# A change to a kernel

A Trainium2 kernel in raw Bass. Each change is traced through the code before it is run; then its result is given, and at the end why.

## The inputs

From the reference program:

~~~python
D_MODEL = 1024
BATCH = 1
SEQ = 1024
DEPTH = 1
DEC_BATCH = 8
DEC_SEQ = 8
PAST_LEN = 2048
PAGE_SIZE = 128
HEAD_DIM = 64
N_RWKV_HEADS = 8
RWKV_WIDTH = N_RWKV_HEADS * HEAD_DIM
N_Q_HEADS = 8
N_KV_HEADS = 2
GROUP = N_Q_HEADS // N_KV_HEADS
ATT_WIDTH = N_Q_HEADS * HEAD_DIM
KV_WIDTH = N_KV_HEADS * HEAD_DIM
MIX_WIDTH = RWKV_WIDTH + ATT_WIDTH
DECAY_LORA = 64
AAA_LORA = 64
GATE_LORA = 128
RWKV_COLS = 3 * RWKV_WIDTH + DECAY_LORA + AAA_LORA + GATE_LORA
IN_COLS = RWKV_COLS + ATT_WIDTH + 2 * KV_WIDTH
RWKV_SPLITS = (RWKV_WIDTH, 2 * RWKV_WIDTH, 3 * RWKV_WIDTH,
               3 * RWKV_WIDTH + DECAY_LORA, 3 * RWKV_WIDTH + DECAY_LORA + AAA_LORA)
WINDOW = 128
ROPE_THETA = 500000.0
ROPE_DIM = HEAD_DIM // 4
D_FF = 2816
N_ADA = 9
NORM_EPS = 1e-5
LNX_EPS = 64e-5
NEG_INF = -1e30
kernel_name = 'hymba_rwkv7_swa_sink_macaron_adaln_step'
~~~

The reference program's inputs, by name, type and shape:

~~~text
x_prompt: float32 [1, 1024, 1024]
x_sample: float32 [8, 8, 1024]
c_prompt: float32 [1, 1024]
c_sample: float32 [8, 1024]
state_wkv: float32 [1, 8, 8, 64, 64]
state_shift: float32 [1, 8, 1792]
cache_k: float32 [1, 8, 128, 2, 64]
cache_v: float32 [1, 8, 128, 2, 64]
w_ada: float32 [1, 1024, 9216]
b_ada: float32 [1, 9216]
norm_ffn1: float32 [1, 1024]
ffn1_w_gu: float32 [1, 1024, 5632]
ffn1_w_down: float32 [1, 2816, 1024]
norm_mix: float32 [1, 1024]
w_in: float32 [1, 1024, 2560]
mu_shift: float32 [1, 1792]
rwkv_w0: float32 [1, 512]
rwkv_w2: float32 [1, 64, 512]
rwkv_a0: float32 [1, 512]
rwkv_a2: float32 [1, 64, 512]
rwkv_g2: float32 [1, 128, 512]
rwkv_k_k: float32 [1, 512]
rwkv_k_a: float32 [1, 512]
rwkv_r_k: float32 [1, 8, 64]
ln_x_w: float32 [1, 512]
ln_x_b: float32 [1, 512]
attn_sinks: float32 [1, 8]
w_out: float32 [1, 1024, 1024]
norm_ffn2: float32 [1, 1024]
ffn2_w_gu: float32 [1, 1024, 5632]
ffn2_w_down: float32 [1, 2816, 1024]
norm_final: float32 [1024]
~~~

## The kernel

This version passes the check below. Parts that the changes do not touch are left out, as marked.

~~~python
from contextlib import ExitStack
import numpy as np
import concourse.bass as bass
from concourse import mybir
F32 = mybir.dt.float32
F32R = mybir.dt.float32r
ALU = mybir.AluOpType
ACT = mybir.ActivationFunctionType
AX = mybir.AxisListType
P = 128
D = 1024
KD = D // P
NP_TOK = 1024
NSEQ = 8
TSEQ = 8
NS_TOK = NSEQ * TSEQ
T = NP_TOK + NS_TOK
D_FF = 2816
N_ADA = 9
HD = 64
RW = 512
PAIRS = RW // P
# ... lines 23 to 29 left out
NT = len(TILES)
# ... lines 31 to 36 left out
    at, out = 0, {}
# ... lines 38 to 43 left out
BASE = 16512
KB = 1024
TB = T * 4
CONST_AT = BASE
X_AT = BASE + 17 * KB
HH_AT = X_AT + KD * TB
HL_AT = HH_AT + KD * TB
WT_AT = HL_AT + KD * TB
# ... lines 52 to 60 left out
def make_constants():
    p = np.arange(P)
    blk = (p[:, None] // HD) == (p[None, :] // HD)
    lo, lc = p % HD, np.arange(HD)
# ... lines 65 to 73 left out
    before, upto = lo[:, None] < lc[None, :], lo[:, None] <= lc[None, :]
# ... lines 75 to 119 left out
class Core:
    def __init__(self, nc, dram, ctx):
        self.nc, self.dram, self.ctx = nc, dram, ctx
        self.phase_sems = []
        self.banks = [ctx.enter_context(nc.psum_tensor(f"banks{i}", [P, 2, 512], F32)) for i in range(4)]
        self.psum = [self.banks[i // 2][:, i % 2] for i in range(8)]
        self.const = self.at("const", CONST_AT, [P, NCONST])
        o = up32(CONST_AT + 4 * NCONST)
        self.mods = self.at("mods", o, [P, N_ADA * KD, 9])
        o = up32(o + 4 * N_ADA * KD * 9)
        self.par1 = self.at("par1", o, [P, N1])
        o = up32(o + 4 * N1)
        self.par2 = self.at("par2", o, [P, N2])
        o = up32(o + 4 * N2)
        self.p_end = self.at("p_end", o, [P, PAIRS, NP_TOK // HD + NSEQ])
        o = up32(o + 4 * PAIRS * (NP_TOK // HD + NSEQ))
        rest = self.at("rest", o, [P, UC + PAIRS])
        self.one_mu, self.one_ka = rest[:, 0:UC], rest[:, UC:]
        o = up32(o + 4 * (UC + PAIRS))
        self.cT = self.at("cT", o, [P, KD, 32])
        self.mod_rows = self.at("mod_rows", o + 1024, [P, 2 * P])
        assert o + 2048 <= X_AT, o + 2048 - X_AT
        self.x = self.at("x", X_AT, [P, KD, T])
        self.hh = self.at("hh", HH_AT, [P, KD, T], F32R)
        self.hl = self.at("hl", HL_AT, [P, KD, T], F32R)
        self.au = self.at("au", R1_AT + 2 * PAIRS * TB, [P, 10 + UC, T])
        self.aa, self.u = self.au[:, 0:PAIRS], self.au[:, 10:]
        self.shift_rows = self.at("shift_rows", KEPT_AT, [P, P])
        self.last_rows = self.at("last_rows", KEPT_AT + 512, [P, P])
        self.prev = self.at("prev", KEPT_AT + 1024, [P, NSEQ * UC])
        self.last = self.at("last", KEPT_AT + 1536, [P, 9, UC])
        self.edge = self.at("edge", KEPT_AT + 2048, [P, UC, 2])
        self.kk_rows = self.at("kk_rows", KEPT_AT + 2176, [P, TW_U])
        self.k_rows = self.at("k_rows", KEPT_AT + 3712, [P, P])
        small = self.at("att_small", KEPT_AT + 4224, [P, 56])
        self.mx, self.neg_mx, self.sums, self.es = ([small[:, 16 * j + 4 * i:16 * j + 4 * i + 4] for j in range(2)] for i in range(4))
        self.sink_p, self.sink_row = small[:, 32:40], small[0:1, 40:48]
        self.sink_s, self.sink4 = small[:, 48:52], small[0:4, 52:54]
        self.qkv = self.at("qkv", QKV_AT, [P, 6, T])
    def at(self, name, off, shape, dt=F32):
        assert off % 4 == 0 and off + 4 * int(np.prod(shape[1:])) <= END, name
        return self.nc.alloc_sbuf_tensor_at(name, shape, dt, offset=off)
# ... lines 162 to 164 left out
    def sem(self, name):
        sem = self.nc.alloc_semaphore(name)
        self.phase_sems.append(sem)
        return sem
# ... lines 169 to 176 left out
    def mod(self, i, k, s0=0, n=1):
        return self.mods[:, i * KD + k, s0:s0 + n]
# ... lines 179 to 182 left out
class Ada:
    def __init__(self, k, name, buffers, bank):
        self.k, self.bank = k, k.psum[bank]
        self.buffers = [k.at(f"{name}{j}", at, [P, 2, D]) for j, at in enumerate(buffers)]
        self.loaded = [k.sem(f"{name}_loaded{j}") for j in range(len(buffers))]
        self.used, self.rows, self.turned, self.added = (k.sem(f"{name}_{n}") for n in ("used", "rows", "turned", "added"))
        self.sems = (*self.loaded, self.used, self.rows, self.turned, self.added)
        self.view = k.dram["w_ada"][0].rearrange("(q k p) (i n) -> q p i k n", p=P, k=2, n=D)
# ... lines 191 to 197 left out
    def product(self, pe, q, b, count):
        pe.wait_ge(self.loaded[b], 16 * count)
        for h in range(2):
            for j in range(4):
                ins = pe.matmul(self.bank[32 * j:32 * j + 32, 0:256], self.k.cT[:, 2 * q + h, :],
                                self.buffers[b][:, h, 256 * j:256 * j + 256], start=(q == 0 and h == 0),
                                stop=(q == 3 and h == 1))
        ins.then_inc(self.used, 1)
# ... lines 206 to 210 left out
    def copy(self, dve, n):
        dve.wait_ge(self.used, 4 * n + 4)
        dve.tensor_copy(self.k.mod_rows[:], self.bank[:, 0:256]).then_inc(self.rows, 1)
    def add(self, dve, n, i, out):
        k = self.k
        at = slice(KD * i, KD * i + KD) if isinstance(i, int) else bass.ds(KD * i, KD)
        dve.wait_ge(self.turned, n + 1)
        dve.tensor_tensor(k.mods[:, at, :].rearrange("p (j h) s -> p j h s", h=2),
                          out.rearrange("p (h j s) -> p j h s", h=2, j=4)[:, :, :, 0:9],
                          k.par1[:, at].rearrange("p (j h) -> p j h", h=2).unsqueeze(3).broadcast_to([P, 4, 2, 9]),
                          ALU.add).then_inc(self.added, 1)
        dve.drain()
    def add_half(self, dve, half, out):
# ... lines 224 to 231 left out
        ins.then_inc(self.added, 1)
# ... lines 233 to 241 left out
class Norm:
    def __init__(self, k, name, i_shift, bank, sq_at, t_at, root_at, order=None):
        self.k, self.i_shift, self.split = k, i_shift, order is not None
        self.order = order or [(t, c) for t in range(NT) for c in range(KD)]
        self.bank = k.psum[bank:bank + NT]
        self.sq = [k.at(f"{name}_sq{j}", sq_at + 4 * SLOT * j, [P, KD // 2, TW]) for j in range(2)]
        self.t = [k.at(f"{name}_t{j}", t_at + SLOT * j, [P, TW]) for j in range(4)]
        self.ts = k.at(f"{name}_ts", t_at + 4 * SLOT, [P, KD, NS_TOK])
        self.root = [k.at(f"{name}_root{t}", root_at + 384 * t, [P, TW // 4]) for t in range(NT)]
        (self.sq_done, self.sq_used, self.root_done, self.inv_done, self.spread_mm, self.t_done, self.hi_done,
         self.lo_even, self.lo_odd, self.samples_done) = (
            k.sem(f"{name}_{n}") for n in ("sq_done", "sq_used", "root_done", "inv_done", "spread_mm", "t_done",
                                           "hi_done", "lo_even", "lo_odd", "samples_done"))
# ... lines 255 to 259 left out
    def squares(self, act, t, j, after=None):
# ... lines 261 to 320 left out
    def low(self, dve, t, c, done):
        a, n = self.spans(t)
        dve.wait_ge(self.hi_done, self.pos(t, c) + 1)
        dve.scalar_tensor_tensor(self.k.hl[:, c, a:a + n], self.t[c % 4][:, 0:n], self.k.mod(self.i_shift, c),
                                 self.k.hh[:, c, a:a + n].bitcast(F32), ALU.add, ALU.subtract).then_inc(done, 1)
    def odd_lows(self, pool, t, chunks=range(KD)):
        a, n = self.spans(t)
        for c in chunks[1::2]:
            pool.wait_ge(self.hi_done, self.pos(t, c) + 1)
            pool.tensor_tensor(self.k.hl[:, c, a:a + n], self.t[c % 4][:, 0:n], self.k.hh[:, c, a:a + n].bitcast(F32),
                               ALU.subtract).then_inc(self.lo_odd, 1)
    def highs(self, act, t, root_next, chunks=range(KD)):
        a, n = self.spans(t)
        for c in chunks:
            act.wait_ge(self.t_done, self.pos(t, c) + 1)
            x = self.t[c % 4][:, 0:n]
            ins = act.activation(self.k.hh[:, c, a:a + n], x, ACT.Identity, bias=self.k.mod(self.i_shift, c))
            if c % 2:
                ins = act.activation(x, x, ACT.Identity, bias=self.k.mod(self.i_shift, c))
# ... lines 340 to 342 left out
    def samples(self, dve):
# ... lines 344 to 347 left out
        dve.tensor_tensor(self.ts[:], k.x[:, :, NP_TOK:T],
# ... lines 349 to 352 left out
        dve.tensor_tensor(ts4, ts4, over(self.i_shift), ALU.add)
        dve.drain()
        dve.tensor_copy(k.hh[:, :, NP_TOK:T], self.ts[:])
        dve.drain()
        dve.tensor_tensor(k.hl[:, :, NP_TOK:T], self.ts[:], k.hh[:, :, NP_TOK:T].bitcast(F32), ALU.subtract
# ... lines 358 to 382 left out
        self.scaled(dve, t, t + 1 < NT)
    def pe(self, pe):
        for t in range(NT):
# ... lines 386 to 397 stand in the diff
    np_ = min(n, NP_TOK - a)
    if isinstance(c, int):
        x, gate = k.x[:, c, :], k.mods[:, i_gate * KD + c, :]
# ... lines 401 to 403 left out
    ins = dve.scalar_tensor_tensor(x[:, a:a + np_], bank[:, 0:np_], gate[:, 0:1], x[:, a:a + np_], ALU.mult, ALU.add)
    if np_ < n:
        ins = dve.tensor_tensor(per_seq(scratch), per_seq(bank[:, np_:n]), over_tokens(gate[:, 1:9]), ALU.mult)
        dve.drain()
        dve.tensor_tensor(x[:, NP_TOK:T], x[:, NP_TOK:T], scratch, ALU.add)
    return ins
class Inputs:
    NX = NP_TOK // P + 1
    def __init__(self, k, norm, ada):
        self.k, self.norm, self.ada, self.turned = k, norm, ada, k.psum[7][:, 256:512]
        self.x_in = [k.at(f"x_in{j}", WT_AT + 24 * KB + 4096 * j, [P, D]) for j in range(self.NX)]
        self.rows1 = k.at("rows1", WT_AT + 60 * KB, [P, P])
        self.rows2 = k.at("rows2", WT_AT + 60 * KB + 512, [P, P])
        self.c_rows = k.at("c_rows", ACT_AT + 12 * KB, [9, D])
        self.first_in, self.const_in, self.rows_in, self.c_in = (k.sem(n) for n in ("first_in", "const_in", "rows_in", "c_in"))
        self.silu_done, self.par_mm, self.par_done, self.c_mm, self.c_done = (
            k.sem(n) for n in ("silu_done", "par_mm", "par_done", "c_mm", "c_done"))
        self.x_loaded = [k.sem(f"x_loaded{j}") for j in range(self.NX)]
        self.x_turned, self.x_low, self.x_high = (k.sem(n) for n in ("x_turned", "x_low", "x_high"))
    def tokens(self, j):
        return min(P, T - P * j)
    def sync_first(self, sp):
        k, d, early = self.k, self.k.dram, sum(CONST_COL["spread"])
# ... lines 427 to 429 left out
        for j in range(self.NX - 1):
            sp.dma_start(self.x_in[j][:], d["x_prompt"][0, P * j:P * j + P, :]).then_inc(self.x_loaded[j], 16)
        sp.dma_start(self.x_in[-1][0:NS_TOK, :], d["x_sample"].rearrange("s t n -> (s t) n")).then_inc(self.x_loaded[-1], 16)
    def sync_second(self, sp):
        k, d, early = self.k, self.k.dram, sum(CONST_COL["spread"])
# ... lines 435 to 437 left out
    def sync_third(self, sp):
        k, d, early = self.k, self.k.dram, sum(CONST_COL["spread"])
# ... lines 440 to 448 left out
    def pool(self, pool):
        d = self.k.dram
        for names, tile, at in ((ROWS1, self.rows1, AT1), (ROWS2, self.rows2, AT2)):
# ... lines 452 to 457 left out
    def pe(self, pe):
        k, norm, ada, ident = self.k, self.norm, self.ada, self.k.c("ident")
        def turn(j):
# ... lines 461 to 465 left out
            for c in range(KD):
                ins = pe.transpose(k.psum[2 * (j % 2) + c // 4][:, (c % 4) * n:(c % 4) * n + n],
                                   self.x_in[j][0:n, P * c:P * c + P], ident[0:n, 0:n])
# ... lines 469 to 495 left out
    def half_product(self, pe, half, q):
        self.ada.product(pe, q, 4 * half + q, 2)
# ... lines 498 to 543 left out
    def dve_mods(self, dve, half):
        k = self.k
        self.ada.add_half(dve, half, self.turned)
        at = KD // 2 * half
        mods, g = k.mods[:, KD + at:KD + at + KD // 2, :], AT1[NORM_OF[1]] + at
        dve.scalar_tensor_tensor(mods, mods, 1.0, k.par1[:, g:g + KD // 2].unsqueeze(2).broadcast_to([P, KD // 2, 9]),
# ... lines 550 to 556 stand in the diff
        self.w = k.dram["w_out"][0]
        self.first = k.at("w_out_first", X_AT + 18 * TB, [P, KD, P])
        self.raw = [k.at(f"w_out_raw{j}", WT_AT + (80 + 4 * j) * KB, [P, KD, P]) for j in range(2)]
        halves = [k.at(f"w_out_split{j}", WT_AT + at, [P, 2, KD, P], F32R) for j, at in enumerate(self.SPLITS)]
        self.hi, self.lo = [t[:, 0] for t in halves], [t[:, 1] for t in halves]
        self.raw_in = [k.sem(f"w_out_raw_in{j}") for j in range(2)]
        self.hi_done, self.lo_done = k.sem("w_out_hi_done"), k.sem("w_out_lo_done")
    def load(self, sp, f, j, raw):
        wr = self.w[0:RW].rearrange("(k p) (f n) -> p f k n", p=P, n=P)
        wa = self.w[RW:].rearrange("(h c p) (f n) -> h p f c n", h=2, p=HD, n=P)
        at = bass.ds(f, 1)
        sp.dma_start(raw[:, 0:4], wr[:, at].rearrange("p o k n -> p (o k) n")).then_inc(self.raw_in[j], 16)
        for h in range(2):
            sp.dma_start(raw[HD * h:HD * h + HD, 4:8], wa[h][:, at].rearrange("p o c n -> p (o c) n")
                         ).then_inc(self.raw_in[j], 16)
class Outputs:
# ... lines 573 to 575 left out
    def __init__(self, k):
        self.k = k
        self.weight = k.at("y_weight", WT_AT, [P, D])
        self.rows = [k.at(f"y_rows{j}", WT_AT + 8 * KB + 4096 * j, [P, D]) for j in range(len(self.TOKENS))]
        self.squares = k.at("y_squares", WT_AT + 44 * KB, [P, 2, D // 2])
        self.sums = k.at("y_sums", TMP_AT + 4 * SLOT + 512, [P, len(self.TOKENS), 4])
        self.weight_in, self.x_final, self.turned, self.squared, self.root_done, self.inv_done, self.half_done, self.half_scaled, self.act_scaled, self.rows_done, self.y_out = (
            k.sem(f"y_{n}") for n in ("weight_in", "x_final", "turned", "squared", "root_done", "inv_done", "half_done", "half_scaled", "act_scaled", "rows_done", "y_out"))
# ... lines 584 to 642 left out
        act.activation(self.row(j, 0), of, ACT.Copy, scale=self.col(j, 3)).then_inc(self.act_scaled, 1)
# ... lines 644 to 668 left out
    def sync(self, sp):
        k = self.k
        for j, (a, n) in enumerate(self.TOKENS):
# ... lines 672 to 677 left out
            sp.dma_start(k.dram["y_prompt"][0, a:a + upto], self.rows[j][0:upto, :]).then_inc(self.y_out, 16)
            if upto < n:
                sp.dma_start(k.dram["y_sample"].rearrange("s t n -> (s t) n"), self.rows[j][upto:n, :]).then_inc(self.y_out, 16)
# ... lines 681 to 684 left out
def ffn(k, name, w_gu, w_down, i_shift):
# ... lines 686 to 721 left out
    else:
        gate, gate_turned, gate_n = Ada(k, "gate2", [WT_AT + 43520], 7), k.psum[7][:, 256:512], 0
        wo, out_scratch = k.w_out, k.at("w_out_scratch", WT_AT + 90112, [P, 2, NS_TOK])
        out_mm, out_free, x_whole = k.sem("w_out_mm"), k.sem("w_out_free"), k.sem("x_whole")
# ... lines 726 to 728 left out
    with nc.Block() as block:
        @block.sync
        def _(sp):
# ... lines 732 to 746 left out
            else:
                for n in range(2, KD):
                    sp.wait_ge(wo.lo_done, n - 1)
                    wo.load(sp, n, n % 2, wo.raw[n % 2])
                sp.wait_ge(out_mm, NT * OUT_WHOLE)
# ... lines 752 to 786 left out
            if first:
# ... lines 788 to 790 left out
                for t, (a, n) in enumerate(TILES):
                    sp.wait_ge(x_final, 2 * t + 2)
                    sp.dma_start(k.dram["x_spill"][:, :, a:a + n], k.x[:, :, a:a + n]).then_inc(k.spilled, 16)
# ... lines 794 to 799 left out
        def _(pool):
# ... lines 801 to 807 left out
            def out_low(n):
                pool.wait_ge(wo.hi_done, n + 1)
                pool.tensor_tensor(wo.lo[n % 4], wo.raw[n % 2][:], wo.hi[n % 4].bitcast(F32), ALU.subtract).then_inc(wo.lo_done, 1)
# ... lines 811 to 850 left out
        def _(pe):
            def up(g, j, t, halves=(0, 1)):
                (a, n), u = TILES[t], NT * j + t
                for h in halves:
                    free, done = ((gate_free, gate_mm), (up_free, up_mm))[h]
                    pe.wait_ge(free, NU * g + u + 1)
                    three_passes(pe, k.psum[2 * (u % 2) + h][:, 0:n],
                                 [(up_hi[j][:, c, h, :], up_lo[j][:, c, h, :], k.hh[:, c, a:a + n],
                                   k.hl[:, c, a:a + n]) for c in range(KD)]).then_inc(done, 1)
            def down(g, t, c, banks=4):
# ... lines 861 to 865 left out
                three_passes(pe, k.psum[4 + v % banks][:, 0:n],
# ... lines 867 to 869 left out
            def output_projection():
                for v, (n, t) in enumerate(OUT_ORDER):
                    a, w = TILES[t]
# ... lines 873 to 881 stand in the diff
                        norm.means(pe, v // 3 - 6)
                    if v in (20, 23):
                        norm.spread(pe, v // 23)
# ... lines 885 to 889 left out
            def group(g, modulation=False):
                for j in range(FC):
                    pe.wait_ge(up_lo_done, FC * g + j + 1)
                    for t in range(NT):
                        u = NT * j + t
                        up(g, j, t)
                        if modulation and 1 <= u <= 4:
                            if u == 1:
                                pe.wait_ge(dn_free, ND * g + 4)
                            late.product(pe, u - 1, 0, 4 * g + u - 4)
# ... lines 900 to 902 left out
                if modulation:
                    pe.wait_ge(late.added, g)
            def first_chunks(t, chunks):
                a, n = TILES[t]
                for c in chunks:
# ... lines 908 to 911 left out
                    rh, rl = k.hh[:, c, a:a + n], k.hl[:, c, a:a + n]
                    for h, done in enumerate((gate_mm, up_mm)):
                        out = k.psum[2 * (t % 2) + h][:, 0:n]
                        pe.matmul(out, up_hi[0][:, c, h, :], rh, start=(c == 0), stop=False)
                        pe.matmul(out, up_hi[0][:, c, h, :], rl, start=False, stop=False)
                        ins = pe.matmul(out, up_lo[0][:, c, h, :], rh, start=False, stop=(c == KD - 1))
                        if c == KD - 1:
                            ins.then_inc(done, 1)
            def first_unit():
                first_chunks(0, (0,))
                pe.wait_ge(ada.added, 1)
# ... lines 923 to 931 left out
                pe.wait_ge(gate.added, gate_n)
                for q in (0, 1):
                    gate.product(pe, q, 4 * gate_n + q, 1)
# ... lines 935 to 938 left out
                for q in (2, 3):
                    gate.product(pe, q, 4 * gate_n + q % 2, 2)
            def first_group():
# ... lines 942 to 958 left out
                pe.wait_ge(gate.added, gate_n + 1)
                downs(0)
            def last_group():
# ... lines 962 to 993 left out
                for n, out in enumerate((k.psum[0], k.psum[3])):
                    hi, lo = win.split_of(n)
# ... lines 996 to 1012 left out
        def _(act):
# ... lines 1014 to 1028 left out
            else:
                act.dma_start(k.x[:, 4:8], k.dram["x_spill"][:, 4:8]).then_inc(k.x_back, 16)
                act.wait_ge(k.wkv_out, 16 * (2 * PAIRS + 1))
                for n in range(1, KD):
                    act.wait_ge(wo.raw_in[n % 2], 48 * (n // 2 + 1))
                    if n >= 4:
                        act.wait_ge(out_mm, NT * (n - 3))
                    act.copy(wo.hi[n % 4], wo.raw[n % 2][:]).then_inc(wo.hi_done, 1)
# ... lines 1037 to 1064 left out
        def _(dve):
# ... lines 1066 to 1086 left out
            def summed(g, v, banks=4):
# ... lines 1088 to 1103 left out
            def output_projection():
                dve.wait_ge(k.x_back, 32)
                for v, (n, t) in enumerate(OUT_ORDER):
# ... lines 1107 to 1111 left out
                    dve.wait_ge(out_mm, v + 1)
# ... lines 1113 to 1218 left out
class InWeights:
    def __init__(self, k):
        w = k.dram["w_in"][0]
        self.wu = w[:, 0:U_COLS].rearrange("(k p) (f n) -> p f k n", p=P, n=P)
        self.wq = w[:, U_COLS:U_COLS + RW].rearrange("(k p) (h c n) -> p c k h n", p=P, h=2, n=HD)
        self.wkv = w[:, U_COLS + RW:].rearrange("(k p) (f n) -> p f k n", p=P, n=P)
        self.first = [k.at(f"w_in_first{j}", WT_AT + 4 * KB * j, [P, KD, P]) for j in range(2)]
        self.raw = [k.at(f"w_in_raw{j}", R2_AT + 4 * KB * j, [P, KD, P]) for j in range(2)]
        hi = [k.at(f"w_in_hi{j}", at, [P, KD, P], F32R) for j, at in enumerate((GATE_AT, GATE_AT + 8 * KB, WT_AT + 40 * KB))]
        lo = [k.at(f"w_in_lo{j}", at, [P, KD, P], F32R) for j, at in enumerate((GATE_AT + 4 * KB, GATE_AT + 12 * KB, WT_AT + 44 * KB))]
        self.hi, self.lo = hi, lo
        self.loaded = [k.sem(f"w_in_loaded{j}") for j in range(2)]
        self.hi_done, self.lo_done, self.mm_done = (k.sem(f"w_in_{n}_done") for n in ("hi", "lo", "mm"))
# ... lines 1232 to 1236 left out
        f, sem = WIN_ORDER[n], self.loaded[n % 2]
# ... lines 1238 to 1245 left out
    def low(self, pool, n):
        hi, lo = self.split_of(n)
        pool.wait_ge(self.hi_done, n + 1)
        pool.tensor_tensor(lo[:], self.raw_of(n)[:], hi[:].bitcast(F32), ALU.subtract).then_inc(self.lo_done, 1)
# ... lines 1250 to 1253 left out
GATE_AT = R2_AT + TB + 4 * RW + 4 * PAIRS * P
# ... lines 1255 to 1266 left out
        ins = pe.matmul(bank[32 * t:32 * t + 8, 0:n], k.c("to_rows")[:, 8 * m:8 * m + 8], sq[:, a:a + n],
                        start=(m == 0), stop=(m == PAIRS - 1))
# ... lines 1269 to 1274 left out
        ins = row_to_heads(k, pe, banks[t], m, t, rows)
# ... lines 1276 to 1384 left out
        def key_factors(t, pairs=range(PAIRS)):
# ... lines 1386 to 1495 left out
def input_projection(k):
# ... lines 1497 to 1533 left out
    def at(n, t):
        return 2 * t + n + 1 if n < 2 else NT * n + t + 1
# ... lines 1536 to 1554 left out
    with k.nc.Block() as block:
# ... lines 1556 to 1617 left out
        def _(pool):
            norm.odd_lows(pool, 2)
            for n in range(2, NC):
# ... lines 1621 to 1625 left out
                if n == N_QKV + 2:
                    pool.wait_ge(roped, 5)
                    pool.tensor_copy(q_new[:].rearrange("p s (c t) -> p s c t", t=TSEQ),
                                     k.qkv[:, 0:4, NP_TOK:T].rearrange("p c (s t) -> p s c t", t=TSEQ)).then_inc(q_done, 1)
            keys_gpsimd(pool)
        @block.tensor
        def _(pe):
            def product(n, t):
                (hi, lo), (a, width) = win.split_of(n), TILES[t]
                if 2 <= n <= N_QKV:
                    pe.wait_ge(q_free, at(n - 1 if n > 2 else 0, t))
                elif n > N_QKV:
                    pe.wait_ge(u_free, slot(n - 1, t) + 1)
                three_passes(pe, bank(n, t)[:, 0:width],
                             [(hi[:, c], lo[:, c], k.hh[:, c, a:a + width], k.hl[:, c, a:a + width])
                              for c in range(KD)]).then_inc(mm_done, 1)
# ... lines 1642 to 1743 left out
            def turn_last(pe):
                pe.wait_ge(z_done, UC)
                pe.wait_ge(t_done, 2 * NA)
                pe.transpose(bank_t[1][0:9 * UC, 0:P], k.last[:].rearrange("p s c -> p (s c)"), k.c("ident")).then_inc(last_mm, 1)
# ... lines 1748 to 1881 left out
        def _(dve):
# ... lines 1883 to 1886 left out
            def add_previous(n, t):
# ... lines 1888 to 1898 left out
                if t == 2:
# ... lines 1900 to 1902 left out
                    dve.scalar_tensor_tensor(z[:, NP_TOK:T:TSEQ], k.prev[:, f:NR:UC], mu, z[:, NP_TOK:T:TSEQ],
                                             ALU.mult, ALU.add).then_inc(z_done, 1)
# ... lines 1905 to 1910 left out
            def rope(c):
# ... lines 1912 to 1917 left out
                dve.tensor_tensor(k.qkv[:, c], k.qkv[:, c], rot[c % 2][:], ALU.add).then_inc(roped, 1)
# ... lines 1919 to 1983 left out
class ChunkSet:
    def __init__(self, k, n, at):
        self.mb = k.at(f"mb{n}", at, [P, 2, PAIRS, HD])
        self.mk = k.at(f"mk{n}", at + 2 * KB, [P, 2, PAIRS, HD])
        self.vk_tok = k.at(f"vk_tok{n}", at + 4 * KB, [P, 2, PAIRS, HD])
        self.b_tok = k.at(f"b_tok{n}", at + 6 * KB, [P, PAIRS, HD])
        self.tt = k.at(f"tt{n}", at + 7 * KB, [P, PAIRS, HD])
        self.v_tok, self.k_tok = self.vk_tok[:, 0], self.vk_tok[:, 1]
class Local:
    def __init__(self, k, s, at):
        self.s = s
        self.t = k.at(f"t{s}", at, [P, PAIRS, HD])
        self.t_pairs = self.t[:].rearrange("p (g e) j -> p g e j", e=2)
        self.x = {m: k.at(f"x{s}_{m}", at + KB if m == 2 else X_AT + 18 * TB + 8 * KB + KB * (4 * s + LOCAL_LEVELS.index(m) - 1),
                          [P, PAIRS, HD]) for m in LOCAL_LEVELS}
        self.bank = [k.psum[2 * s + n] for n in range(2)]
        self.pair = k.banks[s]
        self.turn_bank = k.psum[5 - s]
        self.pe, self.dve, self.tok, self.turned = (
            k.sem(f"local{s}_{n}") for n in ("pe_steps", "dve_steps", "tok_done", "turned"))
# ... lines 2004 to 2053 left out
def rwkv_heads(k):
    d = k.dram
    region_b = X_AT + 22 * TB
    slots = [U_AT + j * TB for j in range(UC)]
    sets = [ChunkSet(k, n, R2_AT + 8 * KB * n) for n in range(3)] + [ChunkSet(k, 3, region_b)]
    streams = [Local(k, s, R2_AT + 24 * KB + 2 * KB * s) for s in range(2)]
    state, w_new, u_new = (k.at(n, slots[12] + KB * j, [P, PAIRS, HD]) for j, n in enumerate(("state", "w_new", "u_new")))
    wkv_rows_t = k.at("wkv_rows", slots[12] + 3 * KB, [HD, 2 * PAIRS, HD])
    rows_in = k.at("rows_in", X_AT + 18 * TB, [P, PAIRS, NSEQ, HD])
# ... lines 2063 to 2065 left out
    decays = k.at("decays", slots[8], [P, PAIRS, NSEQ, HD])
    sq = k.at("dev_sq", slots[10], [P, 4, 384])
    k_seq, b_seq = (k.at(n, R2_AT + 8 * KB * (1 + j), [P, PAIRS, NSEQ, HD]) for j, n in enumerate(("k_seq", "b_seq")))
    rows = k.at("gn_rows", X_AT + 4 * TB, [P, 384])
# ... lines 2070 to 2075 stand in the diff
    w_begun, o_begun, state_read, s_begun = (k.sem(f"seq_{n}") for n in ("w_begun", "o_begun", "state_read", "s_begun"))
    wkv_turned, wkv_rows, bonus_full = k.sem("wkv_turned"), k.sem("wkv_rows"), k.sem("bonus_full")
    (s_rows_in, s_turned, s_state_in, pad_done, decays_done, ends_done, kseq_done, bseq_done, s_w, s_w_new, s_u, s_u_new, s_o,
     s_o_done, s_back, s_back_done) = (
        k.sem(f"smp_{n}") for n in ("rows_in", "turned", "state_in", "pad_done", "decays_done", "ends_done", "kseq_done",
                                    "bseq_done", "w", "w_new", "u", "u_new", "o", "o_done", "back", "back_done"))
    (n_mean, n_dev, n_sq, n_sum, n_var, n_root, n_inv, n_back, n_scaled, n_bonus, n_out, n_hi, n_lo) = (
        k.sem(f"gns_{n}") for n in ("mean", "dev", "sq", "sum", "var", "root", "inv", "back", "scaled", "bonus", "out", "hi", "lo"))
    k.wkv_out, k.x_back = k.sem("wkv_out"), k.sem("x_back")
    (g2_in, f_mean, f_dev, f_sq, f_sum, f_var, f_root, f_inv, f_back, f_scaled, f_bonus, f_gate, f_out, f_hi, f_lo, bias_done,
     att_hi, att_lo) = (
        k.sem(f"gn_{n}") for n in ("g2_in", "mean", "dev", "sq", "sum", "var", "root", "inv", "back", "scaled", "bonus", "gate",
                                   "out", "hi", "lo", "bias_done", "att_hi", "att_lo"))
# ... lines 2089 to 2091 left out
    SROWS = slice(96, 104)
# ... lines 2093 to 2109 left out
    def unit(i):
        t, m = FINISH[i]
        a, n = FTILES[t]
        return m, a, n, slice(32 * t, 32 * t + 8)
# ... lines 2114 to 2116 left out
    def sample(tensor):
        return tensor[:, 0:PAIRS, NP_TOK:T]
# ... lines 2119 to 2126 left out
    with k.nc.Block() as block:
        @block.gpsimd
        def _(pool):
# ... lines 2130 to 2135 left out
            for src, dst in ((4, k_end), (None, b_end)):
                x = sample(k.bb) if src is None else k.u[:, src:src + PAIRS, NP_TOK:T]
# ... lines 2138 to 2140 left out
            for m in range(PAIRS):
                pool.wait_ge(state_done, 2 * m + 1)
# ... lines 2143 to 2146 left out
            for s in range(NSEQ):
                at = slice(NP_TOK + TSEQ * s, NP_TOK + TSEQ * s + TSEQ)
                ins = pool.tensor_copy(a_pad[:, :, s, TSEQ * s:TSEQ * s + TSEQ], k.aa[:, :, at])
            ins.then_inc(pad_done, 1)
            for m in range(PAIRS):
                ins = pool.tensor_tensor(decays[:, m], k.c("ident_folded").unsqueeze(1).broadcast_to([P, NSEQ, HD]),
                                         k.p_end[:, m, NE:].unsqueeze(2).broadcast_to([P, NSEQ, HD]), ALU.mult)
            ins.then_inc(decays_done, 1)
            def low_part(c):
                pool.wait_ge(att_hi, c + 1)
                if c == 2:
                    pool.wait_ge(seq_pe, count(SEQ_PE, NCHUNK - 1, "o"))
                pool.tensor_tensor(k.hl[:, 4 + c], k.qkv[:, c], k.hh[:, 4 + c].bitcast(F32), ALU.subtract).then_inc(att_lo, 1)
            def bonus(i):
                pool.wait_ge(f_scaled, i + 1)
                pool.tensor_tensor(tokens(k.u, i), tokens(k.u, i), tokens(k.bon, i), ALU.add).then_inc(f_bonus, 1)
            def low(i):
                pool.wait_ge(f_hi, i + 1)
                pool.tensor_tensor(tokens(k.hl, i), tokens(k.u, i), tokens(k.hh, i).bitcast(F32), ALU.subtract).then_inc(f_lo, 1)
            for c in range(PAIRS):
                low_part(c)
            pool.wait_ge(wo.hi_done, 1)
            pool.tensor_tensor(wo.lo[0][:], wo.first[:], wo.hi[0][:].bitcast(F32), ALU.subtract).then_inc(wo.lo_done, 1)
            pool.wait_ge(bias_done, PAIRS)
            for i in range(FSAMPLE):
# ... lines 2172 to 2174 left out
                if i == 9:
                    pool.wait_ge(n_scaled, 1)
                    pool.tensor_tensor(sample(k.u), sample(k.u), sample(k.bon), ALU.add).then_inc(n_bonus, 1)
            for i in range(FSAMPLE - 3, FSAMPLE):
                low(i)
                if i == FSAMPLE - 2:
                    pool.wait_ge(n_hi, 1)
                    pool.tensor_tensor(sample(k.hl), sample(k.u), sample(k.hh).bitcast(F32), ALU.subtract).then_inc(n_lo, 1)
        @block.tensor
        def _(pe):
# ... lines 2185 to 2262 left out
            def seq_w(c):
                if c == 0:
                    pe.wait_ge(state_zero, 2)
                else:
                    pe.wait_ge(state_done, c)
# ... lines 2268 to 2344 left out
            def sums(i):
                pe.wait_ge(f_sq, i + 1)
                if i == 0:
                    pe.wait_ge(state_done, NCHUNK)
# ... lines 2349 to 2379 left out
            def sample_back():
# ... lines 2381 to 2384 left out
                for m in range(PAIRS):
                    ins = pe.matmul(half(bank_smp, 0)[:, m], g2[:, P * m:P * m + P], k.u[:, 13, NP_TOK:T], start=True, stop=True)
                ins.then_inc(n_back, 1)
            for c in range(NCHUNK + 1):
# ... lines 2389 to 2391 left out
                if b >= 0:
                    x_step(late, b, 8)
                if q >= 0:
# ... lines 2395 to 2406 stand in the diff
                x_step(early, c, 2)
                if q >= 0:
                    free_of(q, "u")
# ... lines 2410 to 2420 stand in the diff
                if b >= 0:
                    turn_step(late)
                turn_step(early)
                if q >= 0:
                    seq_o(q)
                if b >= 0:
                    t_step(late, b, 32)
                    turned_back(early, c, 4)
# ... lines 2429 to 2435 stand in the diff
            mean(1)
            seq_u(c)
            pe.wait_ge(seq_act, count(SEQ_ACT, c - 1, "o"))
# ... lines 2439 to 2483 left out
        def _(dve):
# ... lines 2485 to 2495 left out
            def level1(st, c):
# ... lines 2497 to 2499 left out
                dve.tensor_tensor(st.t[:], st.t[:], folded("ident"), ALU.add).then_inc(st.dve, 1)
            def x_step(st, c, m):
                dve.wait_ge(st.pe, count(LOCAL_PE, c // 2, f"x{m}"))
                x, product, keep = (blocks(t, m) for t in (st.x[m][:], quarter_columns(st.pair, 0), folded(f"lev{m}")))
                dve.tensor_tensor(x, product, keep, ALU.mult).then_inc(st.dve, 1)
            def t_step(st, c, m):
                dve.wait_ge(st.pe, count(LOCAL_PE, c // 2, f"t{m}"))
                if f"t{m}" == last_step(c):
                    tt = blocks(sets[c % 4].tt[:], m, 1)
                    dve.tensor_tensor(tt, tt, blocks(half(st.bank[0], 0), m, 1), ALU.add).then_inc(st.dve, 1)
                else:
                    t, added = st.t_pairs, quarter(st.pair, 1).rearrange("p e g j -> p g e j")
                    dve.tensor_tensor(t, t, added, ALU.add).then_inc(st.dve, 1)
            def new_state(c):
                dve.wait_ge(seq_pe, count(SEQ_PE, c, "s"))
                dve.wait_ge(state_read, c + 1)
                dve.tensor_tensor(state[:], state[:], s_ps, ALU.add)
                dve.drain()
                dve.tensor_tensor(state[:], state[:], k.p_end[:, :, c:c + 1].broadcast_to([P, PAIRS, HD]), ALU.mult
                                  ).then_inc(state_done, 1)
# ... lines 2520 to 2523 left out
            def variance(group):
# ... lines 2525 to 2527 left out
                for r, n in [(slice(64, 72), 256)] if group else [(slice(0, 8), 384), (slice(32, 40), 384)]:
                    ins = dve.tensor_scalar(rows[r, 0:n], bank_rows[r, 0:n], 1.0 / HD, LNX_EPS, ALU.mult, ALU.add)
                ins.then_inc(f_var, 1)
            def inverse(group):
                r, n = ((slice(0, 40), 384), (slice(64, 72), 256))[group]
# ... lines 2533 to 2549 left out
            def sample_norm(step):
# ... lines 2551 to 2554 left out
                elif step == "var":
                    dve.wait_ge(n_sum, 1)
                    dve.tensor_scalar(rows[SROWS, 0:HD], bank_rows[SROWS, 0:HD], 1.0 / HD, LNX_EPS, ALU.mult, ALU.add
# ... lines 2558 to 2570 left out
            for c in range(NCHUNK + 1):
# ... lines 2572 to 2576 left out
                mask_k(early, c)
                if b >= 0:
                    t_step(late, b, 8)
                level1(early, c)
# ... lines 2581 to 2586 stand in the diff
                    if b >= 0:
                        t_step(late, b, upper)
                    t_step(early, c, lower)
# ... lines 2590 to 2614 left out
        def _(act):
# ... lines 2616 to 2641 left out
            def root(group):
                r, n = ((slice(0, 40), 384), (slice(64, 72), 256))[group]
                act.wait_ge(f_var, group + 1)
                act.activation(rows[r, 0:n], rows[r, 0:n], ACT.Sqrt).then_inc(f_root, 1)
            def high(i):
                act.wait_ge(f_out, i + 1)
                act.copy(tokens(k.hh, i), tokens(k.u, i)).then_inc(f_hi, 1)
# ... lines 2649 to 2654 left out
            def high_part(c):
                act.copy(k.hh[:, 4 + c], k.qkv[:, c]).then_inc(att_hi, 1)
            for c in range(NCHUNK + 1):
# ... lines 2658 to 2667 left out
                for upper, lower in LATE_EARLY:
                    if b >= 0:
                        turned(late, b, upper // 2)
                    turned(early, c, lower // 2)
# ... lines 2672 to 2706 left out
            act.wait_ge(wo.raw_in[0], 48)
            act.wait_ge(f_sum, FSAMPLE)
            act.copy(wo.hi[0][:], wo.first[:]).then_inc(wo.hi_done, 1)
# ... lines 2710 to 2721 left out
            act.copy(sample(k.hh), sample(k.u)).then_inc(n_hi, 1)
# ... lines 2723 to 2727 left out
        def _(sp):
            state_v = d["state_wkv"][0].rearrange("s (m h) i j -> m h i s j", h=2)
            out_v = d["sample_wkv"][0].rearrange("s (m h) i j -> m h i s j", h=2)
# ... lines 2731 to 2742 stand in the diff
                for h, r in enumerate(HALVES):
                    sp.dma_start(out_v[m, h], out_rows[r, m]).then_inc(k.wkv_out, 16)
            sp.wait_ge(wkv_rows, 1)
# ... lines 2746 to 2750 left out
def build(nc, dram):
    with ExitStack() as ctx:
        k = Core(nc, dram, ctx)
        ffn(k, "f1", dram["ffn1_w_gu"], dram["ffn1_w_down"], 0)
# ... lines 2755 to 2757 left out
        ffn(k, "f2", dram["ffn2_w_gu"], dram["ffn2_w_down"], 6)
def kernel(**inputs):
# ... lines 2760 to 2764 left out
    arrays, dram = {}, {}
    for name, value in given.items():
        a = np.ascontiguousarray(value)
        arrays[f"in_{name}"] = a
        dram[name] = nc.dram_tensor(f"in_{name}", a.shape, mybir.dt.from_np(a.dtype), kind="ExternalInput").ap()
    for name, shape in OUTS:
        dram[name] = nc.dram_tensor(f"out_{name}", shape, F32, kind="ExternalOutput").ap()
    dram["x_spill"] = nc.dram_tensor("x_spill", [P, KD, T], F32, kind="Internal").ap()
    build(nc, dram)
    r = run_bass_kernel_spmd(nc, [arrays], core_ids=[0])
    return tuple(r.results[0][f"out_{name}"] for name, _ in OUTS)
~~~

## The check

Each version is built for the chip and then run in the instruction-level simulator with its race detector on. The run must end, and the outputs must be finite and agree with the reference within bounds. A version can fail by a data race, a semaphore race, a deadlock, NaN or inf, wrong values, a read of memory that it has not written, or a refusal by the build. The simulator fills memory that was never written with NaN and refuses most reads of bytes that still belong to an earlier tile.

## Change 1, to the kernel above

~~~diff
--- before.py
+++ after.py
@@ -386,12 +386,12 @@
             self.means(pe, t)
             if t < 2:
                 self.spread(pe, t)
-def three_passes(pe, out, pairs):
+def three_passes(pe, out, pairs, start=True, stop=True):
     last = len(pairs) - 1
     for n, (wh, wl, rh, rl) in enumerate(pairs):
-        pe.matmul(out, wh, rh, start=(n == 0), stop=False)
+        pe.matmul(out, wh, rh, start=(start and n == 0), stop=False)
         pe.matmul(out, wh, rl, start=False, stop=False)
-        ins = pe.matmul(out, wl, rh, start=False, stop=(n == last))
+        ins = pe.matmul(out, wl, rh, start=False, stop=(stop and n == last))
     return ins
 def add_gated(dve, k, i_gate, c, tile, bank, scratch):
     a, n = TILES[tile]
@@ -550,7 +550,52 @@
                                  ALU.add, ALU.mult)
         dve.drain()
 OUT_WHOLE = 5
+AHEAD = 4
+AHEAD_TOK = 256
 OUT_ORDER = [(n, t) for n in range(OUT_WHOLE) for t in range(NT)] + [(n, t) for t in range(NT) for n in range(OUT_WHOLE, KD)]
+class Ahead:
+    def __init__(self, k):
+        self.k = k
+        self.w = k.at("ahead_w", X_AT + 6 * TB - 2 * KB, [P, PAIRS, P])
+        self.x = [k.at("ahead_x", X_AT + 22 * TB - KB, [P, AHEAD_TOK]), k.mod_rows]
+        self.bank = k.psum[7][:, 256:512]
+        self.w_in = k.sem("ahead_w_in")
+        self.x_in = [k.sem(f"ahead_x_in{j}") for j in range(2)]
+        self.x_out = [k.sem(f"ahead_x_out{j}") for j in range(2)]
+        self.summed, self.added = k.sem("ahead_summed"), k.sem("ahead_added")
+        self.per = NP_TOK // AHEAD_TOK
+        self.units = AHEAD * self.per
+    def span(self, i):
+        return i // self.per, slice(AHEAD_TOK * (i % self.per), AHEAD_TOK * (i % self.per) + AHEAD_TOK)
+    def load_w(self, sp, n):
+        wa = self.k.dram["w_out"][0][RW:].rearrange("(h c p) (f n) -> h p f c n", h=2, p=HD, n=P)
+        if n:
+            sp.wait_ge(self.summed, self.per * n)
+        for h, r in enumerate((slice(0, HD), slice(HD, P))):
+            sp.dma_start(self.w[r], wa[h][:, n]).then_inc(self.w_in, 16)
+    def load_x(self, sp, i):
+        n, at = self.span(i)
+        if i >= 2:
+            sp.wait_ge(self.x_out[i % 2], 16 * (i // 2))
+        sp.dma_start(self.x[i % 2][:], self.k.dram["x_spill"][:, n, at]).then_inc(self.x_in[i % 2], 16)
+    def store_x(self, sp, i):
+        n, at = self.span(i)
+        sp.wait_ge(self.added, i + 1)
+        sp.dma_start(self.k.dram["x_spill"][:, n, at], self.x[i % 2][:]).then_inc(self.x_out[i % 2], 16)
+    def product(self, pe, i, c):
+        if not 0 <= i < self.units:
+            return
+        n, at = self.span(i)
+        if c == 0:
+            pe.wait_ge(self.w_in, 32 * (n + 1))
+        ins = pe.matmul(self.bank, self.w[:, c], self.k.qkv[:, c, at], start=(c == 0), stop=(c == PAIRS - 1))
+        if c == PAIRS - 1:
+            ins.then_inc(self.summed, 1)
+    def add(self, dve, i):
+        dve.wait_ge(self.summed, i + 1)
+        dve.wait_ge(self.x_in[i % 2], 16 * (i // 2 + 1))
+        x = self.x[i % 2][:]
+        dve.scalar_tensor_tensor(x, self.bank, self.k.mod(5, self.span(i)[0]), x, ALU.mult, ALU.add).then_inc(self.added, 1)
 class OutWeights:
     SPLITS = (43520, 24 * KB, 32 * KB, 51712)
     def __init__(self, k):
@@ -873,9 +918,18 @@
                     pe.wait_ge(wo.lo_done, n + 1)
                     if v >= 4:
                         pe.wait_ge(out_free, v - 3)
-                    three_passes(pe, k.psum[v % 4][:, 0:w],
-                                 [(wo.hi[n % 4][:, c], wo.lo[n % 4][:, c], k.hh[:, c, a:a + w], k.hl[:, c, a:a + w])
-                                  for c in range(KD)]).then_inc(out_mm, 1)
+                    if n < AHEAD:
+                        if t == NT - 1:
+                            three_passes(pe, k.psum[v % 4][:, NP_TOK - a:w],
+                                         [(wo.hi[n % 4][:, c], wo.lo[n % 4][:, c], k.hh[:, c, NP_TOK:T], k.hl[:, c, NP_TOK:T])
+                                          for c in range(PAIRS, KD)], stop=False)
+                        three_passes(pe, k.psum[v % 4][:, 0:w],
+                                     [(wo.hi[n % 4][:, c], wo.lo[n % 4][:, c], k.hh[:, c, a:a + w], k.hl[:, c, a:a + w])
+                                      for c in range(PAIRS)], start=(t < NT - 1)).then_inc(out_mm, 1)
+                    else:
+                        three_passes(pe, k.psum[v % 4][:, 0:w],
+                                     [(wo.hi[n % 4][:, c], wo.lo[n % 4][:, c], k.hh[:, c, a:a + w], k.hl[:, c, a:a + w])
+                                      for c in range(KD)]).then_inc(out_mm, 1)
                     if v in (16, 18, 20, 22):
                         gate.product(pe, v // 2 - 8, 0, v // 2 - 7)
                     if v in (18, 21):
@@ -2070,6 +2124,7 @@
     g2 = k.at("g2", X_AT + 4 * TB + 1536, [P, RW])
     sq_s, k_end, b_end = (k.at(n, X_AT + 4 * TB + 1536 + KB * (2 + j), [P, PAIRS, HD]) for j, n in enumerate(("sq_s", "k_end", "b_end")))
     wo = k.w_out = OutWeights(k)
+    ahead = Ahead(k)
     NI = NCHUNK // 2
     NE = NP_TOK // HD
     seq_pe, seq_act, state_done, state_zero = (k.sem(n) for n in ("seq_pe_steps", "seq_act_steps", "state_done", "state_zero"))
@@ -2395,12 +2450,14 @@
                     free_of(q, "w")
                 if b >= 0:
                     turn_step(late)
+                ahead.product(pe, b, 2)
                 turn_b(early, c, q)
                 if b >= 0:
                     t_step(late, b, 8)
                 if q >= 0:
                     seq_u(q)
                 gram_a_turn_v(early, c)
+                ahead.product(pe, b, 3)
                 turn_k_state_b(early, c, q)
                 if b >= 0:
                     x_step(late, b, 16)
@@ -2410,11 +2467,14 @@
                 if b >= 0:
                     turn_step(late)
                 turn_step(early)
+                if b >= 0:
+                    pe.wait_ge(ahead.added, c)
                 if q >= 0:
                     seq_s(q)
                 if b >= 0:
                     t_step(late, b, 16)
                 t_step(early, c, 2)
+                ahead.product(pe, c, 0)
                 if b >= 0:
                     x_step(late, b, 32)
                 x_step(early, c, 4)
@@ -2429,7 +2489,12 @@
                     value_w(b)
                 t_step(early, c, 4)
                 if b >= 0:
+                    if b:
+                        pe.wait_ge(state_done, b)
+                    ahead.product(pe, c, 1)
                     seq_w(b)
+                else:
+                    ahead.product(pe, c, 1)
             c = NCHUNK - 1
             cs = sets[c % 4]
             mean(0)
@@ -2581,6 +2646,8 @@
                 for upper, lower in LATE_EARLY:
                     if b >= 0:
                         x_step(late, b, upper)
+                        if lower == 2:
+                            ahead.add(dve, b)
                     x_step(early, c, lower)
                     if q >= 0 and lower == 4:
                         new_state(q)
@@ -2731,12 +2798,23 @@
             for m in range(PAIRS):
                 for h, r in enumerate(HALVES):
                     sp.dma_start(rows_in[r, m], state_v[m, h]).then_inc(s_rows_in, 16)
+            ahead.load_w(sp, 0)
+            ahead.load_x(sp, 0)
+            ahead.load_x(sp, 1)
             sp.dma_start(g2[:], d["rwkv_g2"][0]).then_inc(g2_in, 16)
+            for i in range(ahead.units):
+                if i % ahead.per == ahead.per - 1 and i < ahead.units - 1:
+                    ahead.load_w(sp, i // ahead.per + 1)
+                ahead.store_x(sp, i)
+                if i + 2 < ahead.units:
+                    ahead.load_x(sp, i + 2)
             sp.wait_ge(streams[0].dve, count(LOCAL_DVE, NI, last_step(SAMPLE_CHUNK)))
             wo.load(sp, 1, 1, wo.raw[1])
             sp.wait_ge(s_turned, PAIRS)
             wo.load(sp, 0, 0, wo.first)
             sp.wait_ge(att_lo, PAIRS)
+            for j in range(2):
+                sp.wait_ge(ahead.x_out[j], 16 * (ahead.units // 2))
             sp.dma_start(k.x[:, 0:4], d["x_spill"][:, 0:4]).then_inc(k.x_back, 16)
             for m in range(PAIRS):
                 sp.wait_ge(s_back_done, m + 1)
~~~

### Trace

1. Hunks in order.
 - `three_passes` gains `start` and `stop`.
 - New class `Ahead`: weight tile `ahead_w`, x tiles `ahead_x` and `k.mod_rows`, `psum[7][:, 256:512]`, semaphores `w_in`, `x_in[2]`, `x_out[2]`, `summed`, `added`.
 - Output projection: for `n < AHEAD`, attention chunks are dropped for prompt tokens and kept for samples.
 - `rwkv_heads` creates `ahead`.
 - PE loop: `ahead.product` for parts 2 and 3 of unit b, then 0 and 1 of unit c, with waits on `ahead.added` and `state_done`.
 - DVE loop: `ahead.add(dve, b)` where `lower == 2`.
 - SP: w and x loads, x stores into `x_spill`, and two `x_out` waits before the `k.x[:, 0:4]` reload.

2. `three_passes` defaults give the old flags. In the projection with t = 2, the sample call has `start=True` on columns `NP_TOK - a:w`, chunks 4..7. Does the following `start=False` call over `0:w` add to stale prompt columns? The PSUM page of the Trainium skill states that the first matmul's flag clears the written bits of the whole 2 KiB bank on the quadrants touched. Output is 128 partitions, so the prompt columns overwrite and the sample columns accumulate. For t < 2, `start=True` opens normally. `out_free` is still waited on before either call. The flags are right.

3. Mathematics. `load_w` uses the same `(h c p)` view as `OutWeights.load`; `self.w[r]` is [64, 4, 128], matching `wa[h][:, n]`. `product` sums four chunks of `k.qkv[:, c, at]` in plain F32, [128, 128] by [128, 256]. `add` multiplies by `k.mod(5, n)`, [P, 1], and adds x. Units are 4 * 4 = 16: n = i // 4, 256 tokens each, covering 1024 prompt tokens for n = 0..3. Samples remain in the projection. The `w_out` mapping agrees. Whether modulation 5 is the gate used by `add_gated` in the projection lies in lines left out.

4. Semaphore counts. Unit 0: `w_in` 32, `x_in[0]` 16. Unit 4: `load_w(1)` is issued at i = 3 after `summed` >= 4, and PE waits `w_in` 64. Both issued pairs must finish to reach 64, so partial counts do no harm. Unit 15: `x_in[1]` >= 16 * 8; loads for slot 1 are i = 1, 3, ..., 15, eight of them. `x_out[j]` reaches 16 * 8 = 128. Each x slot has one load and one store in flight at a time, with `load_x(i)` waiting `x_out[i % 2]` 16 * (i // 2). Counts agree.

5. Is there a cycle of waits? At PE iteration c, `product(b, 3)` precedes `pe.wait_ge(ahead.added, c)`. DVE reaches `add(b)` after `x_step(late, b, upper)`; for the pair with `lower == 2` that is presumably 16, and PE issued `x_step(late, b, 16)` before the wait. SP needs `added` 4 only after `summed` 4 has allowed `load_w(1)`; PE at c = 4 then gets `w_in` 64. At c = 16, given NCHUNK = 16, `added` 16 comes from `add(15)`. No cycle appears.

6. Bank 7. Can product part 0 of unit c collide with DVE reading `s_ps`, supposing that tile shares bank 7? `new_state(q)` runs after DVE's `x_step(early, c, 4)`, which waits for the PE x4 step; PE issues that after `product(c, 0)`. Matmuls complete in program order, so part 0 is finished first. Part 1 follows `pe.wait_ge(state_done, b)`, where b = q + 1, so `new_state(q)` is done. `add(b)` is closed against `seq_s` by the `added` wait. Other bank 7 users, if any, are in lines left out.

7. Space of `ahead_w`. TB = 4352. `b_end` ends at X_AT + 4TB + 1536 + 5 * 1024 = 4TB + 6656. `ahead_w` starts at 6TB - 2048 = 4TB + 6656 and is 2048 bytes, ending at 6TB. It abuts exactly. SP's final reload covers only `k.x[:, 0:4]`, ending at 4TB. `k.mod_rows` is [P, 256], the right shape, and its next visible user is the `Ada` copy in the later block.

8. Space of `ahead_x`: X_AT + 22TB - 1024 to 22TB. Local x tiles end at 18TB + 16 KB = 18TB + 16384, and 22TB - 1024 = 18TB + 16384, so they abut. `region_b` starts at 22TB. But `hl` begins at 16TB, so `k.hl[:, 5]` occupies 21TB..22TB, and `ahead_x` is its last 256 tokens. Who writes `k.hl[:, 5]` in this phase? `low_part(1)` on Pool: `pool.tensor_tensor(k.hl[:, 4 + c], ...)`, all T tokens.

9. What orders that write behind the last use of `ahead_x`? Last load is unit 14, last DVE write `add(14)`, last read the DMA of `store_x(14)`. `low_part(1)` waits only `att_hi` >= 2; the `seq_pe` wait is under `c == 2`. `high_part` has no wait within itself. `x_out[0]` would report the store's completion at 128. Its waiters are `load_x(14)` at 112, which covers stores through 12, and SP's new loop at 128. SP's loop comes after `sp.wait_ge(att_lo, PAIRS)`, after all four low parts are done. Could an unseen Act wait close it? No added line lets another engine wait on `x_out`, and SP passes nothing on after waiting 128 before `att_lo`.

10. Could another DMA's completion stand in? `load_x(15)` is issued before `store_x(14)`. The later `wo.load` semaphores do not help: no printed wait on them comes before `low_part(1)`. So the DMA read of `ahead_x` for unit 14 and Pool's write of `hl[:, 5]` are unordered. In time, the store is issued around c = 15 and the low part probably comes well after c = 16, since `hl[:, 4]` overlaps local x tiles. The values would probably be right; the ordering is absent.

11. `x_spill`: `store_x` and the reload of chunks 0..3 are ordered by the two `x_out` waits. Act reloads chunks 4..7, which `Ahead` never writes. Initial `load_x` relies on the `spilled` waits in lines left out.

12. Weighing: arithmetic, counts and accumulation flags hold. The one fault followed to its end is the store of unit 14 out of `ahead_x` against `low_part(1)`, with no wait between them. A detector going by order would report it; one that goes by overlap in time might not. The forecast is a data race, with moderate confidence.

Verdict before the run: it fails with a data race (chance of passing: 38 in 100).

### Result

The version failed with a data race.

~~~text
RaceCondition: Single-core race (core 0)
WRITE(hl_59) without proper synchronization with prior op READ(ahead_x_8022) that updates ahead_x_out0 to 128, but this WRITE only waited on ahead_x_out0 >= 112 since its last clear or decrement (11 increments before that are not counted). The prior op is SDMA packets on HWDGE queue of SP (qSPDynamicHW) engines 0,1,2,3,4,5,6,7,8,9,10,11,12,13,14,15 (#228 on engine 0).
Prior Instruction I-13751 :  SP DMACopy wait:S[ahead_added]>=15 out=[dt.float32@x_spill_set+3776:[[8704, 128], [1, 256]]] in=[dt.float32@ahead_x_8022_set:[[256, 128], [1, 256]]] queue=qSPDynamicHW mode=Copy oob_is_err=True cce_op=AluOpType.bypass single_packet=False ant_dge_precooked=True  update:S[ahead_x_out0]+=16
Current Instruction I-8066 :  PL TensorTensor wait:S[gn_att_hi]>=2 out=[dt.float32r@hl_59_set+5440:[[8704, 128], [1, 1088]]] in=[dt.float32@qkv_69_set+1088:[[6528, 128], [1, 1088]], dt.float32@hh_58_set+5440:[[8704, 128], [1, 1088]]] op=AluOpType.subtract  update:S[gn_att_lo]++1
~~~

## Trying a fix

Steps 8 to 10 found this fault: `ahead_x` is the tail of `hl[:, 5]`. I-13751 is `store_x(14)` (`ahead_added` >= 15, bringing `ahead_x_out0` to 128); I-8066 is `low_part(1)` (`gn_att_hi` >= 2), covered only to 112. Pool needs the wait for 128 before that write.

~~~diff
--- before.py
+++ after.py
@@ -2210,4 +2210,6 @@
             def low_part(c):
                 pool.wait_ge(att_hi, c + 1)
+                if c == 1:
+                    pool.wait_ge(ahead.x_out[0], 16 * (ahead.units // 2))
                 if c == 2:
                     pool.wait_ge(seq_pe, count(SEQ_PE, NCHUNK - 1, "o"))
~~~

The eight even units bring `x_out[0]` to exactly 128, so Pool writes `hl[:, 5]` only after the last store has read `ahead_x`. SP issues that store before its wait for `att_lo`, and the printed producers of `added` need no low part, so no cycle appears. The slot in `mod_rows` is covered by SP's wait for `x_out[1]`. What remains is a fault in the later block or in the values, which the race would have hidden; a pass is likely. Chance of passing: 84 in 100.

The patched version stopped with an error in the simulator.

~~~text
RuntimeError: I-14100: start=False matmul into banks1 accumulates into some of its elements and overwrites others (their has_written bits differ): an earlier matmul of the group wrote a different footprint
~~~

### A second try, on top of the first

The run no longer reports the first race; the error that it now shows was hidden behind that race. `banks1` holds `psum[2]` and `psum[3]`. The first unit that can match is v = 2, with n = 0, t = 2 and bank v % 4 = 2. Its sample call has `start=True` over `NP_TOK - a:w` only, so the bank's bits are cleared and then set on the 64 sample columns. The `start=False` call over `0:w` meets set bits there and clear bits on the prompt columns: it adds to some and overwrites others. Step 2 found that mix right for the chip, but the simulator refuses it. A repair has to open the group at full width. Moving the sample call between two full-width calls also keeps a full-width close, and mends all four n at once.

~~~diff
--- before.py
+++ after.py
@@ -920,11 +920,12 @@
                         pe.wait_ge(out_free, v - 3)
                     if n < AHEAD:
+                        pairs = [(wo.hi[n % 4][:, c], wo.lo[n % 4][:, c], k.hh[:, c, a:a + w], k.hl[:, c, a:a + w])
+                                 for c in range(PAIRS)]
+                        three_passes(pe, k.psum[v % 4][:, 0:w], pairs[:2], stop=False)
                         if t == NT - 1:
                             three_passes(pe, k.psum[v % 4][:, NP_TOK - a:w],
                                          [(wo.hi[n % 4][:, c], wo.lo[n % 4][:, c], k.hh[:, c, NP_TOK:T], k.hl[:, c, NP_TOK:T])
-                                          for c in range(PAIRS, KD)], stop=False)
-                        three_passes(pe, k.psum[v % 4][:, 0:w],
-                                     [(wo.hi[n % 4][:, c], wo.lo[n % 4][:, c], k.hh[:, c, a:a + w], k.hl[:, c, a:a + w])
-                                      for c in range(PAIRS)], start=(t < NT - 1)).then_inc(out_mm, 1)
+                                          for c in range(PAIRS, KD)], start=False, stop=False)
+                        three_passes(pe, k.psum[v % 4][:, 0:w], pairs[2:], start=False).then_inc(out_mm, 1)
                     else:
                         three_passes(pe, k.psum[v % 4][:, 0:w],
~~~

The first matmul now sets the bits on all of `0:w`, so the sample call and the closing call find them uniform and only add. Each product is still summed once, and `out_mm` still rises once per unit, on its last matmul. The samples are added in another order, which alters only rounding. The remaining risk is a wrong value from the early products in bank 7 or from a gate in left-out lines, since no comparison of outputs has yet been reached. Chance of passing: 82 in 100.

The patched version passed the check.

The run confirms both hunks together; the order of the projection's passes was not tested alone, and the patched version was not run on a chip. The added wait cures the race. The reordered passes keep the sums up to rounding and only satisfy the simulator's rule; they mend nothing that a chip would get wrong. Pool gives up running `low_part(1)` and what follows it beside the last even-unit store. "A repair has to open the group at full width" is too strong: separate matmuls for the prompt and the sample columns would also meet uniform bits.

## Why change 1 failed

Two rules decide the case. A compute engine's write over a DMA's source must be ordered behind that DMA's completion. The DMA page of the Trainium skill says of completion that only the full increment shows that a transfer is over. Before the change, no printed DMA of this block used those bytes of `hl[:, 5]` as its source.

The second rule is the simulator's: a `start=False` matmul written as those here must find the written bits of its output all set or all clear. The PSUM page of the Trainium skill describes the choice as made element by element, so the failing order gives the intended sums there. Before the change, every matmul of a projection unit covered the same columns.

A chip has no order between the store and the low part either. A late store would send low parts into `x_spill` and spoil the reloaded x. How often it would be that late is not run; likely rarely.

The trace in hindsight. The forecast of a data race was right, and by the real cause, found in steps 8 to 10. It missed the refusal that came behind it. Step 2 reasoned correctly about the chip's bits, but its "The flags are right", repeated in step 12 as "accumulation flags hold", did not ask whether the simulator accepts a matmul over mixed bits. So "The one fault followed to its end" left a second one standing.

Step 9 has one slip. "Its waiters are `load_x(14)` at 112" and SP's loop leaves out `load_x(2)` to `load_x(12)`, which wait for 16 to 96. The finding stands.

The first result settles step 12's doubt about the detector: it goes by order. Steps 3, 6, 9 and 11 leaned on left-out lines, and so did step 8 for the end of the local x tiles, since `LOCAL_LEVELS` is not printed. Step 5 assumed that `upper` is 16 and NCHUNK is 16. The patched version passed with the early products and their waits as they were, so no fault was found there.

To carry over. When a change puts a DMA buffer over a region that a compute engine writes later, compute the byte overlap. Then check that the writer is ordered behind the last DMA's completion, since a wait on the issuing queue that comes after the write does not help. When it also splits a PSUM group into calls of different widths, check that each `start=False` matmul finds its written bits all set or all clear, because the simulator asked for it here; the chip decides element by element.
